# A change to a kernel

A Trainium2 kernel in Tile. Each change is traced through the code before it is run; then its result is given, and at the end why.

## The inputs

From the reference program:

~~~python
D_MODEL = 1024
BATCH = 1
SEQ = 256
DEPTH = 2
D_FF = 2816
EPS = 1e-6
Q_BLOCK = 128
NEG_INF = -1e30
MLA_HEADS = 8
MLA_NOPE_DIM = 64
MLA_ROPE_DIM = 32
MLA_V_DIM = 64
MLA_Q_RANK = 256
MLA_KV_RANK = 128
ROPE_BASE = 10000.0
DIFF_HEADS = 8
DIFF_HEAD_DIM = 32
POOL_WINDOWS = (2, 4, 8, 16)
POOL_GROUP = 128
POOL_WIDTH = POOL_GROUP * len(POOL_WINDOWS)
N_BRANCH = 3
BRANCH_WIDTH = 512
DIFF_QK = DIFF_HEADS * 2 * DIFF_HEAD_DIM
DIFF_V = DIFF_HEADS * 2 * DIFF_HEAD_DIM
GATE_WIDTH = N_BRANCH * D_MODEL
IN_SPLITS = (MLA_Q_RANK, MLA_KV_RANK, MLA_ROPE_DIM, DIFF_QK, DIFF_QK, DIFF_V, POOL_WIDTH, GATE_WIDTH)
IN_WIDTH = sum(IN_SPLITS)
kernel_name = "hybrid_mla_diffattn_pool_macaron"
~~~

The reference program's inputs, by name, type and shape:

~~~text
x: float32 [1, 256, 1024]
positions: int32 [1, 256]
ffn1_norm: float32 [2, 1024]
ffn1_w_gate: float32 [2, 1024, 2816]
ffn1_w_up: float32 [2, 1024, 2816]
ffn1_w_down: float32 [2, 2816, 1024]
mix_norm: float32 [2, 1024]
w_in: float32 [2, 1024, 5536]
mla_q_norm: float32 [2, 256]
mla_w_uq: float32 [2, 256, 768]
mla_kv_norm: float32 [2, 128]
mla_w_ukv: float32 [2, 128, 1024]
diff_lambda_q1: float32 [2, 32]
diff_lambda_k1: float32 [2, 32]
diff_lambda_q2: float32 [2, 32]
diff_lambda_k2: float32 [2, 32]
diff_subln: float32 [2, 64]
pool_w: float32 [2, 4, 128, 128]
pool_b: float32 [2, 4, 128]
pool_scale: float32 [2, 512]
w_branch: float32 [2, 3, 512, 1024]
w_out: float32 [2, 1024, 1024]
ffn2_norm: float32 [2, 1024]
ffn2_w_gate: float32 [2, 1024, 2816]
ffn2_w_up: float32 [2, 1024, 2816]
ffn2_w_down: float32 [2, 2816, 1024]
final_norm: float32 [1024]
~~~

## The kernel

This version passes the check below.

~~~python
import math
from contextlib import ExitStack
import numpy as np
import concourse.bass as bass
import concourse.tile as tile
from concourse import mybir
from concourse.masks import make_identity
from concourse._compat import with_exitstack
F32 = mybir.dt.float32
F32R = mybir.dt.float32r
I32 = mybir.dt.int32
AF = mybir.ActivationFunctionType
ALU = mybir.AluOpType
AX = mybir.AxisListType
P = 128
D = 1024
S = 256
DEPTH = 2
DFF = 2816
EPS = 1e-6
KD = D // P
KF = DFF // P
NH = 8
ROPE_HALF = 16
MLA_SCALE = 96.0 ** -0.5
DIFF_SCALE = 32.0 ** -0.5
NEG = -1e30
C_CQ, C_DQ, C_DK, C_DV, C_P, C_G = 0, 416, 928, 1440, 1952, 2464
SM_F1, SM_MX, SM_F2, SM_QN, SM_KVN, SM_SUB, SM_PB, SM_PS, SM_N = 0, 8, 16, 24, 26, 27, 28, 32, 36
SM_INV = SM_N * DEPTH
SM_RC = SM_INV + ROPE_HALF
SM_DS = SM_RC + 64
SM_SL = SM_DS + 4
SM_W = SM_SL + NH
def ffn_chunks():
    c = 0
    while c < DFF:
        n = min(512, DFF - c)
        yield c, n
        c += n
def plan():
    tiles = []
    def add(name, layer, k, nk, c, nc_):
        tiles.append((name, layer, k, nk, c, nc_))
    def ffn(layer, pre):
        for c, n in ffn_chunks():
            step = 4 if n == 512 else 8
            for w in ("gate", "up"):
                for k in range(0, KD, step):
                    add(f"{pre}_w_{w}", layer, k, step, c, n)
        for half in range(2):
            for k in range(0, KF, 4):
                add(f"{pre}_w_down", layer, k, min(4, KF - k), half * 512, 512)
    for l in range(DEPTH):
        ffn(l, "ffn1")
        for c, n in ((C_CQ, 416), (C_P, 512), (C_DQ, 512)):
            for k in (0, 4):
                add("w_in", l, k, 4, c, n)
        add("mla_w_uq", l, 0, 2, 0, 768)
        add("ukv", l, 0, 1, 0, 1024)
        for c in (C_DK, C_DV):
            for k in (0, 4):
                add("w_in", l, k, 4, c, 512)
        add("pool", l, 0, 4, 0, 128)
        for half in range(2):
            for i in range(3):
                for k in (0, 4):
                    add("w_in", l, k, 4, C_G + i * D + half * 512, 512)
        for half in range(2):
            for i in (2, 0, 1):
                add(f"w_branch{i}", l, 0, 4, half * 512, 512)
        for half in range(2):
            for k in (0, 4):
                add("w_out", l, k, 4, half * 512, 512)
        ffn(l, "ffn2")
    return tiles
@with_exitstack
def trunk(ctx, tc, x, xt, positions, wall, small, lamrow, fnorm, out):
    nc = tc.nc
    offs, off = {}, 0
    for t in plan():
        offs[t] = off
        off += P * t[3] * t[5]
    const = ctx.enter_context(tc.tile_pool(name="const", bufs=1))
    wp = ctx.enter_context(tc.tile_pool(name="wp", bufs=3))
    s8 = ctx.enter_context(tc.tile_pool(name="s8", bufs=1))
    tp = ctx.enter_context(tc.tile_pool(name="tp", bufs=2))
    sp = ctx.enter_context(tc.tile_pool(name="sp", bufs=4))
    pa = ctx.enter_context(tc.tile_pool(name="pa", bufs=4, space=bass.MemoryType.PSUM))
    pt = ctx.enter_context(tc.tile_pool(name="pt", bufs=3, space=bass.MemoryType.PSUM))
    po = ctx.enter_context(tc.tile_pool(name="po", bufs=1, space=bass.MemoryType.PSUM))
    def acc():
        return pa.tile([P, 512], F32, tag="acc", name="acc")
    def trp():
        return pt.tile([P, 512], F32, tag="tr", name="tr")
    def big(shape, dt, name):
        return s8.tile(shape, dt, tag="s8", name=name, bufs=7)
    def big2(shape, dt, name):
        return s8.tile(shape, dt, tag="y", name=name, bufs=3)
    h = const.tile([P, 2, D], F32, name="h")
    ident = const.tile([P, P], F32, name="ident")
    sm = const.tile([P, SM_W], F32, name="sm")
    mhalf = const.tile([P, 16], F32, name="mhalf")
    nc.scalar.dma_start(out=sm, in_=small)
    xT = s8.tile([P, KD, S], F32, tag="s8", name="xT", bufs=7)
    make_identity(nc, ident)
    nc.vector.memset(mhalf, -0.5)
    def col(l, at, n=1):
        return sm[:, l * SM_N + at:l * SM_N + at + n]
    def wsrc(spec):
        _, _, _, nk, _, n = spec
        return wall[offs[spec]:offs[spec] + P * nk * n].rearrange("(p k n) -> p k n", p=P, k=nk)
    def wraw(spec):
        raw = wp.tile([P, spec[3], spec[5]], F32, tag="raw", name="raw")
        nc.sync.dma_start(out=raw, in_=wsrc(spec))
        return raw
    def wsplit(spec):
        _, _, _, nk, _, n = spec
        raw = wp.tile([P, nk, n], F32, tag="raw", name="raw")
        hi = wp.tile([P, nk, n], F32R, tag="hi", name="hi")
        lo = wp.tile([P, nk, n], F32R, tag="lo", name="lo")
        first = offs[spec] < 4 * P * 2048
        step = 1 if first else nk
        for k in range(0, nk, step):
            ks = slice(k, k + step)
            nc.sync.dma_start(out=raw[:, ks], in_=wsrc(spec)[:, ks])
            if offs[spec] == 0 and k < 3:
                u.first(2 * k + 2)
            elif offs[spec] == P * 2048:
                nc.sync.dma_start(out=h[:, k // 2, k % 2 * 512:(k % 2 + 1) * 512],
                                  in_=x[k // 2 * P:(k // 2 + 1) * P, k % 2 * 512:(k % 2 + 1) * 512])
        fl = lambda a: a.rearrange("p k n -> p (k n)")
        rawf, hif, lof = fl(raw), fl(hi), fl(lo)
        step = n if first else nk * n // 2
        for k in range(0, nk * n, step):
            ks = slice(k, k + step)
            nc.scalar.copy(out=hif[:, ks], in_=rawf[:, ks])
            nc.vector.tensor_tensor(out=lof[:, ks], in0=rawf[:, ks], in1=hif[:, ks].bitcast(F32), op=ALU.subtract)
        return hi, lo
    def mm3(ps, lh, ll, rh, rl, start, stop):
        nc.tensor.matmul(ps, lhsT=lh, rhs=rh, start=start, stop=False)
        nc.tensor.matmul(ps, lhsT=lh, rhs=rl, start=False, stop=False)
        nc.tensor.matmul(ps, lhsT=ll, rhs=rh, start=False, stop=stop)
    def gemm_tokens(specs, xh, xl, n, before=None, tail=1):
        ps = [acc(), acc()]
        last = specs[-1][2] + specs[-1][3] - 1
        parts = [[s] for s in specs[:-tail]] + [specs[-tail:]]
        for part in parts:
            w = [(s[2] + j, hi[:, j, :], lo[:, j, :]) for s in part for hi, lo in (wsplit(s),) for j in range(s[3])]
            if before and part is parts[-1]:
                before()
            order = [(k, wh, wl, t) for k, wh, wl in w for t in range(2)]
            if part is parts[-1]:
                order.sort(key=lambda o: o[3])
            for k, wh, wl, t in order:
                tk = slice(t * P, (t + 1) * P)
                mm3(ps[t][:, :n], xh(k)[:, tk], xl(k)[:, tk], wh, wl, k == 0, k == last)
        return ps
    def rsqrt_mean(dst, src, n):
        nc.vector.tensor_scalar(out=dst, in0=src, scalar1=1.0 / n, scalar2=EPS, op0=ALU.mult, op1=ALU.add)
        nc.gpsimd.tensor_tensor(out=dst, in0=dst, in1=mhalf[:, :dst.shape[1]], op=ALU.pow)
    class Norm:
        def __init__(self, l, at):
            self.l, self.at = l, at
            self.hi = big([P, KD, S], F32R, "uhi")
            self.lo = big([P, KD, S], F32R, "ulo")
            self.ss = sp.tile([P, 2, 2], F32, tag="ss", name="ss", bufs=2)
        def half(self, n):
            for j in range(2):
                ps = trp()
                for i in range(2):
                    k = n * 4 + j * 2 + i
                    for t in range(2):
                        nc.tensor.transpose(
                            out=ps[:, (i * 2 + t) * P:(i * 2 + t + 1) * P],
                            in_=h[:, t, k * P:(k + 1) * P], identity=ident)
                for i in range(2):
                    k = n * 4 + j * 2 + i
                    g = col(self.l, self.at + k)
                    src = ps[:, i * S:(i + 1) * S]
                    nc.scalar.activation(out=self.hi[:, k, :], in_=src, func=AF.Identity, scale=g)
                    nc.vector.scalar_tensor_tensor(
                        out=self.lo[:, k, :], in0=src, scalar=g, in1=self.hi[:, k, :].bitcast(F32),
                        op0=ALU.mult, op1=ALU.subtract)
            self.squares(n)
        def first(self, k0):
            nc.sync.dma_start(out=xT[:, k0:k0 + 2], in_=xt[k0 * P:(k0 + 2) * P].rearrange("(k p) s -> p k s", p=P))
            for k in range(k0, k0 + 2):
                g = col(self.l, self.at + k)
                nc.vector.tensor_scalar(out=self.hi[:, k, :], in0=xT[:, k, :], scalar1=g, scalar2=None, op0=ALU.mult)
                nc.vector.scalar_tensor_tensor(out=self.lo[:, k, :], in0=xT[:, k, :], scalar=g,
                                               in1=self.hi[:, k, :].bitcast(F32), op0=ALU.mult, op1=ALU.subtract)
        def squares(self, n):
            for t in range(2):
                sq = tp.tile([P, 512], F32, tag="C", name="sq")
                nc.scalar.activation(out=sq, in_=h[:, t, n * 512:(n + 1) * 512], func=AF.Square,
                                     accum_out=self.ss[:, n, t:t + 1])
        def factor(self):
            self.r = sp.tile([P, 2], F32, tag="r", name="r", bufs=2)
            nc.vector.tensor_tensor(out=self.r, in0=self.ss[:, 0, :], in1=self.ss[:, 1, :], op=ALU.add)
            rsqrt_mean(self.r, self.r, D)
        def xh(self, k):
            return self.hi[:, k, :]
        def xl(self, k):
            return self.lo[:, k, :]
    def split_evac(hi, lo, src, scale=None):
        if scale is None:
            nc.scalar.copy(out=hi, in_=src)
            nc.vector.tensor_tensor(out=lo, in0=src, in1=hi.bitcast(F32), op=ALU.subtract)
        else:
            nc.scalar.activation(out=hi, in_=src, func=AF.Identity, scale=scale)
            nc.vector.scalar_tensor_tensor(out=lo, in0=src, scalar=scale, in1=hi.bitcast(F32),
                                           op0=ALU.mult, op1=ALU.subtract)
    def ffn(l, pre, u, following, midway=None):
        ghi = [big([P, 8, S], F32R, "ghi") for _ in range(3)]
        glo = [big2([P, 8, S], F32R, "glo") for _ in range(3)]
        for c, n in ffn_chunks():
            if c == 1024 and midway:
                midway(g[0][:, :2])
            step = 4 if n == 512 else 8
            ks = range(0, KD, step)
            pg = gemm_tokens([(f"{pre}_w_gate", l, k, step, c, n) for k in ks], u.xh, u.xl, n)
            if c == 0:
                if l == 0 and pre == "ffn1":
                    u.squares(0)
                    u.squares(1)
                u.factor()
            sg = [tp.tile([P, 512], F32, tag="B", name="sg") for _ in range(2)]
            for t in range(2):
                nc.scalar.activation(out=sg[t][:, :n], in_=pg[t][:, :n], func=AF.Silu, scale=u.r[:, t:t + 1])
            pu = gemm_tokens([(f"{pre}_w_up", l, k, step, c, n) for k in ks], u.xh, u.xl, n)
            g = [tp.tile([P, 512], F32, tag="A", name="g", bufs=4) for _ in range(2)]
            for t in range(2):
                nc.vector.scalar_tensor_tensor(out=g[t][:, :n], in0=pu[t][:, :n], scalar=u.r[:, t:t + 1],
                                               in1=sg[t][:, :n], op0=ALU.mult, op1=ALU.mult)
            for j in range(0, n // P, 2):
                ps = trp()
                for i in range(2):
                    for t in range(2):
                        nc.tensor.transpose(out=ps[:, (i * 2 + t) * P:(i * 2 + t + 1) * P],
                                            in_=g[t][:, (j + i) * P:(j + i + 1) * P], identity=ident)
                k = c // P + j
                split_evac(ghi[k // 8][:, k % 8:k % 8 + 2, :].rearrange("p k s -> p (k s)"),
                           glo[k // 8][:, k % 8:k % 8 + 2, :].rearrange("p k s -> p (k s)"), ps)
        nxt = following() if following else None
        for half in range(2):
            pd = gemm_tokens([(f"{pre}_w_down", l, k, min(4, KF - k), half * 512, 512) for k in range(0, KF, 4)],
                             lambda k: ghi[k // 8][:, k % 8, :], lambda k: glo[k // 8][:, k % 8, :], 512,
                             tail=1 if nxt else 2)
            for t in range(2):
                hs = h[:, t, half * 512:(half + 1) * 512]
                nc.vector.scalar_tensor_tensor(out=hs, in0=pd[t], scalar=0.5, in1=hs, op0=ALU.mult, op1=ALU.add)
            if nxt:
                nxt.half(half)
            elif l == DEPTH - 1 and pre == "ffn2":
                last_half(half)
        return nxt
    cosk = const.tile([P, 2, ROPE_HALF], F32, name="cosk")
    sink = const.tile([P, 2, ROPE_HALF], F32, name="sink")
    cosq = const.tile([P, 2, ROPE_HALF], F32, name="cosq")
    sinq = const.tile([P, 2, ROPE_HALF], F32, name="sinq")
    mask = const.tile([P, S], F32, name="mask")
    ndist = const.tile([P, 2, S], F32, name="ndist")
    neglam = const.tile([P, DEPTH], F32, name="neglam")
    subc = const.tile([P, DEPTH], F32, name="subc")
    groups = [(0, range(p, NH, 2), P) for p in range(2)]
    groups += [(1, range(p + 4 * j, p + 4 * j + 4, 2), S) for j in range(2) for p in range(2)]
    def tables(after):
        pi = sp.tile([P, 2], I32, tag="pi", name="pi", bufs=1)
        pr = tp.tile([P, S], I32, tag="C", name="pr")
        nc.gpsimd.tensor_copy(out=pi, in_=after.bitcast(I32))
        nc.gpsimd.tensor_copy(out=pr[:, :2], in_=after.bitcast(I32))
        nc.scalar.dma_start(out=pi, in_=positions.rearrange("b (t p) -> (b p) t", p=P))
        nc.scalar.dma_start(out=pr, in_=positions.broadcast_to([P, S]))
        part = big([P, 2, 2, S], F32, "part")
        ci = sp.tile([P, 2, 2], I32, tag="ci", name="ci", bufs=1)
        cf = sp.tile([P, 2, 2], F32, tag="cf", name="cf", bufs=1)
        ri = tp.tile([P, 2, S], I32, tag="C", name="ri")
        rf = tp.tile([P, 2, S], F32, tag="B", name="rf")
        for src, di, df in ((pi, ci, cf), (pr, ri, rf)):
            nc.vector.tensor_scalar(out=di[:, 0, :], in0=src, scalar1=12, scalar2=None, op0=ALU.arith_shift_right)
            nc.vector.tensor_scalar(out=di[:, 1, :], in0=src, scalar1=4095, scalar2=None, op0=ALU.bitwise_and)
            nc.vector.tensor_copy(out=df, in_=di)
        for t in range(2):
            nc.vector.tensor_scalar(out=part[:, t, 0, :], in0=rf[:, 0, :], scalar1=cf[:, 0, t:t + 1], scalar2=4096.0,
                                    op0=ALU.subtract, op1=ALU.mult)
            nc.vector.tensor_scalar(out=part[:, t, 1, :], in0=rf[:, 1, :], scalar1=cf[:, 1, t:t + 1], scalar2=None,
                                    op0=ALU.subtract)
            nc.vector.tensor_tensor(out=part[:, t, 0, :], in0=part[:, t, 0, :], in1=part[:, t, 1, :], op=ALU.add)
            nc.vector.scalar_tensor_tensor(out=ndist[:, t, :], in0=part[:, t, 0, :], scalar=-1.0, in1=part[:, t, 0, :],
                                           op0=ALU.mult, op1=ALU.min)
            nc.gpsimd.affine_select(out=ndist[:, t, :], in_=ndist[:, t, :], compare_op=ALU.is_ge, fill=-1e33,
                                    base=t * P, pattern=[[-1, S]], channel_multiplier=1)
        nc.gpsimd.memset(mask, 0.0)
        nc.gpsimd.affine_select(out=mask, in_=mask, compare_op=ALU.is_ge, fill=NEG,
                                base=P, pattern=[[-1, S]], channel_multiplier=1)
        pf = sp.tile([P, 2], F32, tag="pf", name="pf", bufs=1)
        nc.vector.tensor_copy(out=pf, in_=pi)
        ang = sp.tile([P, 2, ROPE_HALF], F32, tag="ang", name="ang", bufs=1)
        kk = sp.tile([P, 2, ROPE_HALF], F32, tag="kk", name="kk", bufs=1)
        for t in range(2):
            nc.vector.tensor_scalar(out=ang[:, t, :], in0=sm[:, SM_INV:SM_INV + ROPE_HALF], scalar1=pf[:, t:t + 1],
                                    scalar2=None, op0=ALU.mult)
        nc.vector.tensor_scalar(out=kk, in0=ang, scalar1=1.0 / (2.0 * math.pi), scalar2=12582912.0,
                                op0=ALU.mult, op1=ALU.add)
        nc.vector.tensor_scalar(out=kk, in0=kk, scalar1=-12582912.0, scalar2=None, op0=ALU.add)
        rest = 2.0 * math.pi
        for bits in (5, 13, 21, 40):
            c = math.floor(rest * 2.0 ** bits) / 2.0 ** bits if bits < 40 else rest
            rest -= c
            nc.vector.scalar_tensor_tensor(out=ang, in0=kk, scalar=-c, in1=ang, op0=ALU.mult, op1=ALU.add)
        lim = 3.1415925
        nc.vector.tensor_scalar(out=ang, in0=ang, scalar1=lim, scalar2=-lim, op0=ALU.min, op1=ALU.max)
        nc.scalar.activation(out=sink, in_=ang, func=AF.Sin)
        nc.scalar.activation(out=kk, in_=ang, func=AF.Abs)
        nc.vector.tensor_scalar(out=kk, in0=kk, scalar1=-1.0, scalar2=math.pi / 2, op0=ALU.mult, op1=ALU.add)
        nc.scalar.activation(out=cosk, in_=kk, func=AF.Sin)
        nc.vector.tensor_scalar(out=sinq, in0=sink, scalar1=MLA_SCALE, scalar2=None, op0=ALU.mult)
        nc.vector.tensor_scalar(out=cosq, in0=cosk, scalar1=MLA_SCALE, scalar2=None, op0=ALU.mult)
        lr = tp.tile([P, DEPTH, 4, 32], F32, tag="C", name="lr")
        nc.scalar.dma_start(out=lr.rearrange("p l f d -> p (l f d)"), in_=lamrow.broadcast_to([P, DEPTH * P]))
        lpr = tp.tile([P, DEPTH, 2, 32], F32, tag="C", name="lpr")
        nc.vector.tensor_tensor(out=lpr, in0=lr[:, :, 0::2, :], in1=lr[:, :, 1::2, :], op=ALU.mult)
        le = sp.tile([P, DEPTH, 2], F32, tag="le", name="le", bufs=1)
        nc.vector.tensor_reduce(out=le, in_=lpr, axis=AX.X, op=ALU.add)
        nc.scalar.activation(out=le, in_=le, func=AF.Exp)
        for l in range(DEPTH):
            li = 0.8 - 0.6 * math.exp(-0.3 * l)
            nc.vector.tensor_tensor(out=neglam[:, l:l + 1], in0=le[:, l, 1:2], in1=le[:, l, 0:1], op=ALU.subtract)
            nc.vector.tensor_scalar(out=neglam[:, l:l + 1], in0=neglam[:, l:l + 1], scalar1=-li, scalar2=None, op0=ALU.add)
            nc.vector.tensor_scalar(out=subc[:, l:l + 1], in0=col(l, SM_SUB), scalar1=1.0 - li, scalar2=None, op0=ALU.mult)
    def rope(eng, dst1, dst2, x1, x2, cos, sin, shape, out_shape=None):
        tmp = [sp.tile(shape, F32, tag="rt", name="rt", bufs=4) for _ in range(4)]
        eng.tensor_tensor(out=tmp[0], in0=x1, in1=cos, op=ALU.mult)
        eng.tensor_tensor(out=tmp[1], in0=x2, in1=sin, op=ALU.mult)
        eng.tensor_tensor(out=tmp[2], in0=x2, in1=cos, op=ALU.mult)
        eng.tensor_tensor(out=tmp[3], in0=x1, in1=sin, op=ALU.mult)
        b = [t.broadcast_to(out_shape) if out_shape else t for t in tmp]
        eng.tensor_tensor(out=dst1, in0=b[0], in1=b[1], op=ALU.subtract)
        eng.tensor_tensor(out=dst2, in0=b[2], in1=b[3], op=ALU.add)
    def mixing(l, u, following):
        wi = lambda c, n: [("w_in", l, k, 4, c, n) for k in (0, 4)]
        ps = gemm_tokens(wi(C_CQ, 416), u.xh, u.xl, 416)
        u.factor()
        dg = tp.tile([P, 2, P], F32, tag="C", name="dg")
        for t in range(2):
            nc.vector.tensor_scalar(out=dg[:, t, :], in0=ident, scalar1=u.r[:, t:t + 1], scalar2=None, op0=ALU.mult)
        prb = trp()
        nc.tensor.matmul(prb[:, :S], lhsT=ones, rhs=dg.rearrange("p t q -> p (t q)"), start=True, stop=True)
        rb = tp.tile([P, S], F32, tag="rb", name="rb", bufs=1)
        nc.vector.tensor_copy(out=rb, in_=prb[:, :S])
        sq2 = sp.tile([P, 2, 2], F32, tag="sq2", name="sq2", bufs=2)
        r2 = sp.tile([P, 2], F32, tag="r2", name="r2", bufs=2)
        nc.vector.tensor_tensor(out=r2, in0=u.r, in1=u.r, op=ALU.mult)
        for t in range(2):
            for i, (a, b) in enumerate(((0, 256), (256, 384))):
                sq = tp.tile([P, 512], F32, tag="C", name="sq")
                nc.scalar.activation(out=sq[:, :b - a], in_=ps[t][:, a:b], func=AF.Square,
                                     accum_out=sq2[:, t, i:i + 1])
            nc.vector.tensor_scalar(out=sq2[:, t, :], in0=sq2[:, t, :], scalar1=r2[:, t:t + 1], scalar2=None, op0=ALU.mult)
        nc.vector.tensor_scalar(out=sq2[:, :, 0], in0=sq2[:, :, 0], scalar1=1.0 / 256, scalar2=EPS, op0=ALU.mult, op1=ALU.add)
        nc.vector.tensor_scalar(out=sq2[:, :, 1], in0=sq2[:, :, 1], scalar1=1.0 / 128, scalar2=EPS, op0=ALU.mult, op1=ALU.add)
        sq2f = sq2.rearrange("p t i -> p (t i)")
        nc.gpsimd.tensor_tensor(out=sq2f, in0=sq2f, in1=mhalf[:, :4], op=ALU.pow)
        cs = []
        for t in range(2):
            nc.vector.tensor_scalar(out=sq2[:, t, :], in0=sq2[:, t, :], scalar1=u.r[:, t:t + 1], scalar2=None, op0=ALU.mult)
            c = tp.tile([P, 512], F32, tag="B", name="c")
            nc.vector.tensor_scalar(out=c[:, :256], in0=ps[t][:, :256], scalar1=sq2[:, t, 0:1], scalar2=None, op0=ALU.mult)
            nc.vector.tensor_scalar(out=c[:, 256:384], in0=ps[t][:, 256:384], scalar1=sq2[:, t, 1:2], scalar2=None, op0=ALU.mult)
            kr = sp.tile([P, 32], F32, tag="kr", name="kr", bufs=2)
            nc.vector.tensor_scalar(out=kr, in0=ps[t][:, 384:416], scalar1=u.r[:, t:t + 1], scalar2=None, op0=ALU.mult)
            krr = c[:, 384:512].rearrange("p (r d) -> p r d", r=4)
            rope(nc.gpsimd, krr[:, :, :16], krr[:, :, 16:], kr[:, :16], kr[:, 16:], cosk[:, t, :], sink[:, t, :], [P, 1, 16], [P, 4, 16])
            cs.append(c)
        cTh = tp.tile([P, 3, S], F32R, tag="cTh", name="cTh", bufs=1)
        cTl = tp.tile([P, 3, S], F32R, tag="cTl", name="cTl", bufs=1)
        q8 = big([P, 8, S], F32, "q8")
        k8 = big([P, 8, S], F32, "k8")
        qT, kT = q8[:96], k8[:96]
        d8 = big([P, 2, 4, S], F32, "d8")
        v8 = big([P, 2, 2, 512], F32, "v8")
        pp = big([P, 2, 4, S], F32, "pp")
        dqT, dkT = d8[:, 0], d8[:, 1]
        pT = pp[:, 0]
        def gemm_dims(c, evac):
            w = [wsplit(spec) for spec in wi(c, 512)]
            for j in range(2):
                ps = acc()
                for i in range(2):
                    m = j * 2 + i
                    for k in range(KD):
                        wh, wl = w[k // 4]
                        mm3(ps[:, i * S:(i + 1) * S], wh[:, k % 4, m * P:(m + 1) * P], wl[:, k % 4, m * P:(m + 1) * P],
                            u.xh(k), u.xl(k), k == 0, k == KD - 1)
                evac(j, ps.rearrange("p (i s) -> p i s", i=2))
        rbb = rb.rearrange("p (o s) -> p o s", o=1).broadcast_to([P, 2, S])
        def scaled(dst, const_):
            def evac(j, ps):
                for i in range(2):
                    nc.vector.scalar_tensor_tensor(out=dst[:, j * 2 + i, :], in0=ps[:, i, :], scalar=const_(j * 2 + i), in1=rb,
                                                   op0=ALU.mult, op1=ALU.mult)
            return evac
        yT = {}
        gemm_dims(C_P, scaled(pT, lambda j: 1.0))
        for j in range(2):
            ptr = trp()
            for i in range(2):
                for t in range(2):
                    nc.tensor.transpose(out=ptr[:, (i * 2 + t) * P:(i * 2 + t + 1) * P],
                                        in_=cs[t][:, (j * 2 + i) * P:(j * 2 + i + 1) * P], identity=ident)
            for i in range(2):
                src = ptr[:, i * S:(i + 1) * S]
                if j * 2 + i < 3:
                    split_evac(cTh[:, j * 2 + i, :], cTl[:, j * 2 + i, :], src, col(l, SM_QN + j * 2 + i))
                else:
                    for e, copy in enumerate((nc.scalar.copy, nc.vector.tensor_copy)):
                        copy(out=k8[64:96, 4 * e:4 * e + 4, :],
                             in_=src[64:96].rearrange("p (o s) -> p o s", o=1).broadcast_to([32, 4, S]))
        gemm_dims(C_DQ, scaled(dqT, lambda j: sm[:, SM_DS + j:SM_DS + j + 1]))
        qns = []
        uqh, uql = wsplit(("mla_w_uq", l, 0, 2, 0, 768))
        for t in range(2):
            cb = cosq[:, t:t + 1, :].broadcast_to([P, 4, 16])
            sb = sinq[:, t:t + 1, :].broadcast_to([P, 4, 16])
            for j in range(2):
                ps = acc()
                for k in range(2):
                    tk, cs_ = slice(t * P, (t + 1) * P), slice(j * 384, (j + 1) * 384)
                    mm3(ps[:, :384], cTh[:, k, tk], cTl[:, k, tk], uqh[:, k, cs_], uql[:, k, cs_], k == 0, k == 1)
                psv = ps[:, :384].rearrange("p (h d) -> p h d", d=96)
                qn = tp.tile([P, 4, 96], F32, tag="qn", name="qn", bufs=4)
                qns.append((t, j, qn))
                qr = sp.tile([P, 4, 32], F32, tag="qr", name="qr", bufs=2)
                nc.scalar.mul(out=qn[:, :, :64], in_=psv[:, :, :64], mul=MLA_SCALE)
                nc.vector.tensor_copy(out=qr, in_=psv[:, :, 64:])
                rope(nc.vector, qn[:, :, 64:80], qn[:, :, 80:], qr[:, :, :16], qr[:, :, 16:], cb, sb, [P, 4, 16])
        kvh, kvl = wsplit(("ukv", l, 0, 1, 0, 1024))
        for j in range(4):
            ps = acc()
            for i in range(2):
                m = j * 2 + i
                cs_ = slice(m * 64, (m + 1) * 64)
                mm3(ps[:64, i * S:(i + 1) * S], kvh[:, 0, cs_], kvl[:, 0, cs_], cTh[:, 2, :], cTl[:, 2, :], True, True)
            nc.vector.tensor_copy(out=kT[:64, 2 * j:2 * j + 2, :].rearrange("p i s -> p (i s)"), in_=ps[:64])
        for t in range(2):
            ps = acc()
            tk = slice(t * P, (t + 1) * P)
            mm3(ps, cTh[:, 2, tk], cTl[:, 2, tk], kvh[:, 0, 512:], kvl[:, 0, 512:], True, True)
            nc.scalar.copy(out=v8[:, 0, t, :], in_=ps)
        for t, j, qn in qns:
            ptr = trp()
            for i in range(4):
                nc.tensor.transpose(out=ptr[:96, i * P:(i + 1) * P], in_=qn[:, i, :], identity=ident)
            nc.vector.tensor_copy(out=qT[:, 4 * j:4 * j + 4, t * P:(t + 1) * P],
                                  in_=ptr[:96].rearrange("p (i q) -> p i q", i=4))
        def scores_mla(g):
            qt, hds, nk = groups[g]
            ps = trp()
            for i, hd in enumerate(hds):
                nc.tensor.matmul(ps[:, i * nk:(i + 1) * nk], lhsT=qT[:, hd, qt * P:(qt + 1) * P], rhs=kT[:, hd, :nk],
                                 start=True, stop=True)
            return ps
        def scores_diff(g, m):
            qt, hds, nk = groups[g]
            ps = trp()
            for i, hd in enumerate(hds):
                a = ((hd % 2) * 2 + m) * 32
                nc.tensor.matmul(ps[:, i * nk:(i + 1) * nk], lhsT=dqT[a:a + 32, hd // 2, qt * P:(qt + 1) * P],
                                 rhs=dkT[a:a + 32, hd // 2, :nk], start=True, stop=True)
            return ps
        def softmax(g, ps, bias, sums, slope):
            qt, hds, nk = groups[g]
            nh = len(hds)
            e = tp.tile([P, 512], F32, tag="A", name="e", bufs=4)
            mx = sp.tile([P, 4], F32, tag="mx", name="mx")
            for i in range(nh):
                sl = slice(i * nk, (i + 1) * nk)
                nc.vector.tensor_tensor_reduce(out=e[:, sl], in0=ps[:, sl], in1=bias, scale=-1.0, scalar=3e38,
                                               op0=ALU.add, op1=ALU.min, accum_out=mx[:, i:i + 1])
            if slope:
                nc.vector.tensor_tensor(out=mx[:, :nh], in0=mx[:, :nh], in1=sm[:, SM_SL + hds[0]:SM_SL + hds[-1] + 1:2],
                                        op=ALU.mult)
            for i, hd in enumerate(hds):
                sl = slice(i * nk, (i + 1) * nk)
                nc.scalar.activation(out=e[:, sl], in_=e[:, sl], func=AF.Exp, bias=mx[:, i:i + 1],
                                     scale=-(2.0 ** -(hd + 1)) if slope else -1.0, accum_out=sums[:, i:i + 1])
            return e
        def attend(g, e, v, o):
            qt, hds, nk = groups[g]
            ptr = trp()
            for j in range(4):
                nc.tensor.transpose(out=ptr[:, j * P:(j + 1) * P], in_=e[:, j * P:(j + 1) * P], identity=ident)
            eT = tp.tile([P, 512], F32, tag="C", name="eT")
            nc.vector.tensor_copy(out=eT, in_=ptr)
            nkt = nk // P
            for i, hd in enumerate(hds):
                for kt in range(nkt):
                    j = i * nkt + kt
                    nc.tensor.matmul(o[:, hd * 64:(hd + 1) * 64], lhsT=eT[:, j * P:(j + 1) * P],
                                     rhs=v[:, kt, hd * 64:(hd + 1) * 64], start=(kt == 0), stop=(kt == nkt - 1))
        def heads(ap):
            return ap.rearrange("p (h d) -> p h d", h=NH)
        def over64(ap):
            return ap.rearrange("p (h o) -> p h o", o=1).broadcast_to([P, NH, 64])
        def finish(branch, qt, o1, scale):
            y = yT[branch]
            ptr = trp()
            for j in range(4):
                nc.tensor.transpose(out=ptr[:, j * P:(j + 1) * P], in_=o1[:, j * P:(j + 1) * P], identity=ident)
            split_evac(y[:, 0, :, qt * P:(qt + 1) * P], y[:, 1, :, qt * P:(qt + 1) * P],
                       ptr.rearrange("p (j q) -> p j q", j=4), scale)
        def normalised(o, sums):
            rs = sp.tile([P, NH], F32, tag="rs", name="rs")
            nc.vector.reciprocal(out=rs, in_=sums)
            o1 = tp.tile([P, 512], F32, tag="B", name="o1")
            nc.vector.tensor_tensor(out=heads(o1), in0=heads(o), in1=over64(rs), op=ALU.mult)
            return o1
        yT[0] = big2([P, 2, 4, S], F32R, "y0")
        late = []
        for qt in range(2):
            o = po.tile([P, 512], F32, tag="o", name="o")
            sums = sp.tile([P, NH], F32, tag="sum", name="sums")
            for g in range(6):
                if groups[g][0] != qt:
                    continue
                _, hds, nk = groups[g]
                hs = slice(hds[0], hds[-1] + 1, 2)
                e = softmax(g, scores_mla(g), mask[:, S - nk:], sums[:, hs], False)
                attend(g, e, v8[:, 0], o)
            late.append((0, qt, normalised(o, sums), None))
            if qt == 1:
                finish(*late.pop(0))
        gemm_dims(C_DK, scaled(dkT, lambda j: 1.0))
        ps = gemm_tokens(wi(C_DV, 512), u.xh, u.xl, 512)
        for t in range(2):
            nc.scalar.activation(out=v8[:, 1, t, :], in_=ps[t], func=AF.Identity, scale=u.r[:, t:t + 1])
        finish(*late.pop(0))
        eng = nc.gpsimd
        for g in range(4):
            src = pT[:, g, :]
            for lev in range(g + 1):
                w = 1 << lev
                dst = pp[:, 1, (g % 2) * 2 + lev % 2, :]
                eng.tensor_tensor(out=dst[:, w:], in0=src[:, w:], in1=src[:, :S - w], op=ALU.add)
                eng.tensor_copy(out=dst[:, :w], in_=src[:, :w])
                src = dst
            w = 2 << g
            rc = sm[:, SM_RC + g * 16:SM_RC + (g + 1) * 16]
            eng.tensor_tensor(out=src[:, :16], in0=src[:, :16], in1=rc, op=ALU.mult)
            eng.tensor_tensor(out=pT[:, g, :16], in0=src[:, :16], in1=pT[:, g, :16], op=ALU.subtract)
            eng.tensor_scalar(out=src[:, 16:], in0=src[:, 16:], scalar1=1.0 / w, scalar2=None, op0=ALU.mult)
            eng.tensor_tensor(out=pT[:, g, 16:], in0=src[:, 16:], in1=pT[:, g, 16:], op=ALU.subtract)
        pw = wraw(("pool", l, 0, 4, 0, 128))
        yT[2] = big2([P, 2, 4, S], F32R, "y2")
        for j in range(2):
            ps = acc()
            for i in range(2):
                g = 2 * j + i
                nc.tensor.matmul(ps[:, i * S:(i + 1) * S], lhsT=pw[:, g, :], rhs=pT[:, g, :], start=True, stop=True)
            y = tp.tile([P, 2, S], F32, tag="C", name="yp")
            for i in range(2):
                g = 2 * j + i
                nc.vector.tensor_scalar(out=y[:, i, :], in0=ps[:, i * S:(i + 1) * S], scalar1=col(l, SM_PB + g),
                                        scalar2=col(l, SM_PS + g), op0=ALU.add, op1=ALU.mult)
            split_evac(yT[2][:, 0, 2 * j:2 * j + 2, :], yT[2][:, 1, 2 * j:2 * j + 2, :], y)
        yT[1] = big2([P, 2, 4, S], F32R, "y1")
        for qt in range(2):
            o = po.tile([P, 512], F32, tag="o", name="o")
            s0 = sp.tile([P, NH], F32, tag="sum", name="s0")
            s1 = sp.tile([P, NH], F32, tag="sum1", name="s1", bufs=2)
            for g in range(6):
                if groups[g][0] != qt:
                    continue
                _, hds, nk = groups[g]
                nh, sl2 = len(hds), slice(hds[0], hds[-1] + 1, 2)
                bs = ndist[:, qt, :nk]
                e0 = softmax(g, scores_diff(g, 0), bs, s0[:, sl2], True)
                e1 = softmax(g, scores_diff(g, 1), bs, s1[:, sl2], True)
                cf = sp.tile([P, 4], F32, tag="cfd", name="cfd")
                nc.vector.reciprocal(out=cf[:, :nh], in_=s1[:, sl2])
                nc.vector.scalar_tensor_tensor(out=cf[:, :nh], in0=s0[:, sl2], scalar=neglam[:, l:l + 1],
                                               in1=cf[:, :nh], op0=ALU.mult, op1=ALU.mult)
                for i in range(nh):
                    sl = slice(i * nk, (i + 1) * nk)
                    nc.vector.scalar_tensor_tensor(out=e0[:, sl], in0=e1[:, sl], scalar=cf[:, i:i + 1], in1=e0[:, sl],
                                                   op0=ALU.mult, op1=ALU.add)
                attend(g, e0, v8[:, 1], o)
            o1 = normalised(o, s0)
            sq = tp.tile([P, 512], F32, tag="C", name="sq")
            nc.vector.tensor_tensor(out=sq, in0=o1, in1=o1, op=ALU.mult)
            hs = sp.tile([P, NH], F32, tag="hs", name="hs")
            nc.vector.tensor_reduce(out=hs, in_=heads(sq), axis=AX.X, op=ALU.add)
            rsqrt_mean(hs, hs, 64)
            nc.gpsimd.tensor_tensor(out=heads(o1), in0=heads(o1), in1=over64(hs), op=ALU.mult)
            late.append((1, qt, o1, subc[:, l:l + 1]))
            if qt == 1:
                finish(*late.pop(0))
        rh = sp.tile([P, 2], F32, tag="rh", name="rh", bufs=2)
        nc.vector.tensor_scalar(out=rh, in0=u.r, scalar1=0.5, scalar2=None, op0=ALU.mult)
        gate = [big([P, 2, D], F32, "gate") for _ in range(3)]
        for half in range(2):
            for i in range(3):
                ps = gemm_tokens(wi(C_G + i * D + half * 512, 512), u.xh, u.xl, 512)
                for t in range(2):
                    nc.scalar.activation(out=gate[i][:, t, half * 512:(half + 1) * 512], in_=ps[t], func=AF.Tanh,
                                         scale=rh[:, t:t + 1])
        def merged(half):
            for j in range(2):
                ptr = trp()
                for i in range(2):
                    for t in range(2):
                        nc.tensor.transpose(out=ptr[:, (i * 2 + t) * P:(i * 2 + t + 1) * P],
                                            in_=m[:, half, t, (2 * j + i) * P:(2 * j + i + 1) * P], identity=ident)
                split_evac(mT[half][:, 0, 2 * j:2 * j + 2, :].rearrange("p k s -> p (k s)"),
                           mT[half][:, 1, 2 * j:2 * j + 2, :].rearrange("p k s -> p (k s)"), ptr, 0.5)
        m = big([P, 2, 2, 512], F32, "m")
        mT = big([P, 2, 4, S], F32R, "mT0"), big([P, 2, 4, S], F32R, "mT1")
        for half in range(2):
            for n, i in enumerate((2, 0, 1)):
                while n == 2 and late:
                    finish(*late.pop(0))
                ps = gemm_tokens([(f"w_branch{i}", l, 0, 4, half * 512, 512)],
                                 lambda k: yT[i][:, 0, k, :], lambda k: yT[i][:, 1, k, :], 512)
                if half and n == 0:
                    merged(0)
                for t in range(2):
                    mh = m[:, half, t, :]
                    gt = gate[i][:, t, half * 512:(half + 1) * 512]
                    if n == 0:
                        nc.vector.scalar_tensor_tensor(out=mh, in0=gt, scalar=1.0, in1=ps[t], op0=ALU.add, op1=ALU.mult)
                    else:
                        tmp = tp.tile([P, 512], F32, tag="C", name="tmp")
                        nc.vector.scalar_tensor_tensor(out=tmp, in0=gt, scalar=1.0, in1=ps[t], op0=ALU.add, op1=ALU.mult)
                        nc.vector.tensor_tensor(out=mh, in0=mh, in1=tmp, op=ALU.add)
        nxt = following()
        for half in range(2):
            ps = gemm_tokens([("w_out", l, k, 4, half * 512, 512) for k in (0, 4)],
                             lambda k: mT[k // 4][:, 0, k % 4, :], lambda k: mT[k // 4][:, 1, k % 4, :], 512,
                             (lambda: merged(1)) if half == 0 else None)
            for t in range(2):
                hs = h[:, t, half * 512:(half + 1) * 512]
                nc.vector.tensor_tensor(out=hs, in0=ps[t], in1=hs, op=ALU.add)
            nxt.half(half)
        return nxt
    ones = const.tile([P, P], F32, name="ones")
    nc.vector.memset(ones, 1.0)
    hf = {}
    def last_half(n):
        if n == 0:
            hf["fn"] = big([P, D], F32, "fn")
            nc.scalar.dma_start(out=hf["fn"], in_=fnorm.broadcast_to([P, D]))
            hf["ss"] = sp.tile([P, 2, 2], F32, tag="ss", name="ss", bufs=2)
            hf["o"] = big([P, 2, D], F32, "of")
            hf["r"] = sp.tile([P, 2], F32, tag="r", name="r", bufs=2)
        ss, o, r = hf["ss"], hf["o"], hf["r"]
        ns = slice(n * 512, (n + 1) * 512)
        for t in range(2):
            sq = tp.tile([P, 512], F32, tag="C", name="sq")
            nc.scalar.activation(out=sq, in_=h[:, t, ns], func=AF.Square, accum_out=ss[:, n, t:t + 1])
            rt, s_ = r[:, t:t + 1], ss[:, n, t:t + 1]
            nc.vector.tensor_tensor(out=o[:, t, ns], in0=h[:, t, ns], in1=hf["fn"][:, ns], op=ALU.mult)
            if n == 0:
                nc.vector.tensor_scalar(out=rt, in0=s_, scalar1=1.0 / D, scalar2=EPS, op0=ALU.mult, op1=ALU.add)
                continue
            nc.vector.scalar_tensor_tensor(out=rt, in0=s_, scalar=1.0 / D, in1=rt, op0=ALU.mult, op1=ALU.add)
            nc.gpsimd.tensor_tensor(out=rt, in0=rt, in1=mhalf[:, :1], op=ALU.pow)
            nc.vector.tensor_scalar(out=o[:, t, :512], in0=o[:, t, :512], scalar1=rt, scalar2=None, op0=ALU.mult)
            nc.sync.dma_start(out=out[t * P:(t + 1) * P, :512], in_=o[:, t, :512])
            nc.scalar.activation(out=o[:, t, 512:], in_=o[:, t, 512:], func=AF.Identity, scale=rt)
            nc.scalar.dma_start(out=out[t * P:(t + 1) * P, 512:], in_=o[:, t, 512:])
    u = Norm(0, SM_F1)
    u.first(0)
    for l in range(DEPTH):
        u = ffn(l, "ffn1", u, lambda: Norm(l, SM_MX), tables if l == 0 else None)
        u = mixing(l, u, lambda: Norm(l, SM_F2))
        u = ffn(l, "ffn2", u, (lambda: Norm(l + 1, SM_F1)) if l + 1 < DEPTH else None)
def packed_weights(inputs):
    arrays = {k: inputs[k] for k in ("ffn1_w_gate", "ffn1_w_up", "ffn1_w_down", "w_in", "mla_w_uq", "w_out",
                                     "ffn2_w_gate", "ffn2_w_up", "ffn2_w_down")}
    ukv = inputs["mla_w_ukv"].reshape(DEPTH, P, NH, 2, 64)
    arrays["ukv"] = ukv.transpose(0, 1, 3, 2, 4).reshape(DEPTH, P, 1024)
    arrays["pool"] = inputs["pool_w"].reshape(DEPTH, 4 * P, P)
    for i in range(3):
        arrays[f"w_branch{i}"] = inputs["w_branch"][:, i]
    parts = []
    for name, l, k, nk, c, n in plan():
        block = arrays[name][l, k * P:(k + nk) * P, c:c + n]
        parts.append(block.reshape(nk, P, n).transpose(1, 0, 2).reshape(-1))
    return np.concatenate(parts)
def packed_small(inputs):
    small = np.zeros((P, SM_W), np.float32)
    for l in range(DEPTH):
        b = l * SM_N
        for at, name in ((SM_F1, "ffn1_norm"), (SM_MX, "mix_norm"), (SM_F2, "ffn2_norm"), (SM_QN, "mla_q_norm"),
                         (SM_KVN, "mla_kv_norm"), (SM_PB, "pool_b"), (SM_PS, "pool_scale")):
            v = inputs[name][l].reshape(-1, P)
            small[:, b + at:b + at + v.shape[0]] = v.T
        small[:64, b + SM_SUB] = inputs["diff_subln"][l]
        small[64:, b + SM_SUB] = inputs["diff_subln"][l]
    small[:, SM_INV:SM_INV + ROPE_HALF] = np.float32(10000.0) ** (-np.arange(ROPE_HALF, dtype=np.float32) / ROPE_HALF)
    for j in range(4):
        small[:64, SM_DS + j] = np.float32(DIFF_SCALE) * np.float32(2.0) ** (2 * j + 1)
        small[64:, SM_DS + j] = np.float32(DIFF_SCALE) * np.float32(2.0) ** (2 * j + 2)
    small[:, SM_SL:SM_SL + NH] = np.float32(2.0) ** -np.arange(1, NH + 1)
    for g in range(4):
        small[:, SM_RC + g * 16:SM_RC + (g + 1) * 16] = np.float32(1) / np.minimum(np.arange(16) + 1, 2 << g).astype(np.float32)
    return small
def kernel(**inputs):
    import concourse.bacc as bacc
    from concourse.bass_utils import run_bass_kernel_spmd
    inputs = {k: np.asarray(v) for k, v in inputs.items()}
    arrays = {
        "x": np.ascontiguousarray(inputs["x"].reshape(S, D)),
        "xt": np.ascontiguousarray(inputs["x"].reshape(S, D).T),
        "positions": np.ascontiguousarray(inputs["positions"].reshape(1, S)),
        "wall": packed_weights(inputs),
        "small": packed_small(inputs),
        "lamrow": np.concatenate([inputs[f"diff_lambda_{n}"][l] for l in range(DEPTH) for n in ("q1", "k1", "q2", "k2")]).reshape(1, -1),
        "fnorm": np.ascontiguousarray(inputs["final_norm"].reshape(1, D)),
    }
    nc = bacc.Bacc("TRN2", target_bir_lowering=False, num_devices=1)
    aps = [nc.dram_tensor(k, a.shape, mybir.dt.from_np(a.dtype), kind="ExternalInput").ap() for k, a in arrays.items()]
    out = nc.dram_tensor("out", (S, D), F32, kind="ExternalOutput").ap()
    with tile.TileContext(nc) as tc:
        trunk(tc, *aps, out)
    r = run_bass_kernel_spmd(nc, [arrays], core_ids=[0])
    return r.results[0]["out"].reshape(1, S, D)
~~~

## The check

Each version is built for the chip and then run in the instruction-level simulator with its race detector on. The run must end, and the outputs must be finite and agree with the reference within bounds. A version can fail by a data race, a semaphore race, a deadlock, NaN or inf, wrong values, a read of memory that it has not written, or a refusal by the build. The simulator fills memory that was never written with NaN and refuses most reads of bytes that still belong to an earlier tile. Tile gives a tile its slot at its first write; tiles of one tag take their slots in the order in which the code first writes them, while other ready work may be reordered; a deadlock over slots is found when the kernel is built.

## Change 1, to the kernel above

~~~diff
--- before.py
+++ after.py
@@ -124,11 +124,14 @@
         for k in range(0, nk, step):
             ks = slice(k, k + step)
             nc.sync.dma_start(out=raw[:, ks], in_=wsrc(spec)[:, ks])
-            if offs[spec] == 0 and k < 3:
-                u.first(2 * k + 2)
-            elif offs[spec] == P * 2048:
+            if first and offs[spec] + k * P * 512 < 7 * P * 512:
+                u.first(offs[spec] // (P * 512) + k + 1)
+            elif P * 512 * 7 <= offs[spec] + k * P * 512 < P * 512 * 11:
+                k_ = k
+                k = offs[spec] // (P * 512) + k - 7
                 nc.sync.dma_start(out=h[:, k // 2, k % 2 * 512:(k % 2 + 1) * 512],
                                   in_=x[k // 2 * P:(k // 2 + 1) * P, k % 2 * 512:(k % 2 + 1) * 512])
+                k = k_
         fl = lambda a: a.rearrange("p k n -> p (k n)")
         rawf, hif, lof = fl(raw), fl(hi), fl(lo)
         step = n if first else nk * n // 2
@@ -184,8 +187,8 @@
                         op0=ALU.mult, op1=ALU.subtract)
             self.squares(n)
         def first(self, k0):
-            nc.sync.dma_start(out=xT[:, k0:k0 + 2], in_=xt[k0 * P:(k0 + 2) * P].rearrange("(k p) s -> p k s", p=P))
-            for k in range(k0, k0 + 2):
+            for k in (k0,):
+                nc.sync.dma_start(out=xT[:, k, :], in_=xt[k * P:(k + 1) * P])
                 g = col(self.l, self.at + k)
                 nc.vector.tensor_scalar(out=self.hi[:, k, :], in0=xT[:, k, :], scalar1=g, scalar2=None, op0=ALU.mult)
                 nc.vector.scalar_tensor_tensor(out=self.lo[:, k, :], in0=xT[:, k, :], scalar=g,
~~~

### Trace

1. The diff, hunk by hunk.
- Hunk 1 (in `wsplit`): the hook after each weight slab load. The old code ran `u.first(2 * k + 2)` on the tile at offset 0 and the four `h` loads on the tile at `P * 2048`. The new code indexes by slab, `offs[spec] // (P * 512) + k`, and runs `u.first(index + 1)` below 7 and an `h` load from 7 to 10. It touches `xT`, `hi`, `lo`, `h` and the sync queue.
- Hunk 2 (in `Norm.first`): one 128-row slab of `xt` per call instead of two. It touches `xT[:, k, :]`, `hi[:, k, :]`, `lo[:, k, :]` and `sm`.
- No pool, tag, tile shape or PSUM bank changes.

2. Slab numbering. `plan()` begins with `ffn(0, "ffn1")`, c = 0, n = 512, step 4: gate k=0, gate k=4, up k=0, up k=4. Each tile holds `P * 4 * 512 = P * 2048` elements, so the offsets in slab units are 0, 4, 8, 12. `first = offs[spec] < 4 * P * 2048` means below 16 slabs, so exactly these four tiles have `first` true and step 1.

3. Are all eight k slabs of `hi` and `lo` still produced? `u.first(0)` before the loop now writes only k = 0.
- Gate tile 0, k = 0..3: indices 0, 1, 2, 3 give `u.first(1)`, `(2)`, `(3)`, `(4)`.
- Gate tile 1 (slab offset 4), k = 0, 1, 2: indices 4, 5, 6 give `u.first(5)`, `(6)`, `(7)`.
- Gate tile 1, k = 3: index 7 is not below 7, so no call.

The set is 0..7, each once. For the order against readers: the matmuls on gate tile 0 read k 0..3, traced after `wsplit` of that tile, when 0..4 are written. Those on gate tile 1 read 4..7, traced after its `wsplit`, when `u.first(7)` is in. This closes with `for part in parts`, which traces `wsplit` before `mm3`.

4. Shapes in hunk 2. The destination `xT[:, k, :]` is [128, 256]; the source `xt[k * P:(k + 1) * P]` is 128 rows of 256. At k = 7 the rows are 896..1023 of 1024, in bounds. The same F32 on both sides needs no cast, so the sync queue may carry it, by the Trainium skill's DMA page. The two vector instructions keep their operands. Nothing is wrong there.

5. Does the reuse of `k` inside the loop spoil anything? `ks = slice(k, k + step)` is taken before, `k_` saves the value and `k = k_` restores it; the `for` iterator assigns afresh anyway. Later loops rebind `k`. It is harmless.

6. Can a later weight tile fall into the `elif`? That needs an index of 7..10. Later tiles begin at slab 16 or above, so neither branch fires, and `u.first` is not called on a later `u`.

7. Where are the four `h` loads issued now? The index minus 7 gives the load number.
- Index 7, gate tile 1, k = 3: number 0, `h[:, 0, 0:512]` from x rows 0..127.
- Index 8, up tile 0, k = 0: number 1, `h[:, 0, 512:1024]`.
- Index 9, up tile 0, k = 1: number 2, `h[:, 1, 0:512]` from rows 128..255.
- Index 10, up tile 0, k = 2: number 3, `h[:, 1, 512:1024]`.
- Index 11, up tile 0, k = 3: nothing.

The contents and indices match the old ones. Three of the four have moved from the gate tiles to the first up tile.

8. Who reads `h` first, and is that after the up tile? In `ffn`, for c = 0, the order of the code is:
- `pg = gemm_tokens([(f"{pre}_w_gate", ...)])`, which runs `wsplit` on gate tiles 0 and 1;
- `if l == 0 and pre == "ffn1": u.squares(0); u.squares(1)`;
- `u.factor()`, then the Silu activations;
- `pu = gemm_tokens([(f"{pre}_w_up", ...)])`, which runs `wsplit` on the up tiles.

`squares(n)` issues `nc.scalar.activation(out=sq, in_=h[:, t, n * 512:(n + 1) * 512], func=AF.Square, accum_out=self.ss[:, n, t:t + 1])`. By hand:
- n = 0, t = 0: reads `h[:, 0, 0:512]`, written at index 7. Good.
- n = 0, t = 1: reads `h[:, 1, 0:512]`, whose load is traced at index 9, later in the code.
- n = 1, t = 0: reads `h[:, 0, 512:1024]`, load at index 8, later.
- n = 1, t = 1: reads `h[:, 1, 512:1024]`, load at index 10, later.

Three of the four reads precede their only writer in the traced order.

9. Could the scheduler put the loads in front of the reads? Dependencies follow the order of the trace: the read comes first and the load second, so the pair is a write-after-read, and the load must be held until the Square is done. Reordering of ready work cannot turn it round. Does any other line fill `h` earlier? `h` is `const.tile([P, 2, D], ...)`; no memset touches it, and `first` reads `xt` into `xT`, not `h`. The next writers are the residual updates at the end of `ffn`. So bytes of `h` not yet written are read on every schedule.

10. Consequence. The `const` pool has one slot for `h` and no earlier tile to lend it data, so those bytes are the never-written fill, NaN. The Square for n = 0, t = 1 reads them; if the reads went through, `ss[:, 0, 1]`, `ss[:, 1, 0]` and `ss[:, 1, 1]` would become NaN, `factor()` would sum them, and both columns of `r` would be NaN. `sg`, `g` and everything after would follow. The cause and the first event is the read itself, at the second Square.

11. Remaining places. The sync queue's order around the up tile gains only loads. The held-back loads wait for Squares that depend on index 7 and on no later load, so there is no cycle and no deadlock. No race appears, since the write-after-read pair is tracked.

12. Weighing. Slab coverage, shapes and loop variables hold. The fault is the move of three `h` loads past `u.squares(0)` and `u.squares(1)`; it is certain on every schedule and is met early in the run. The forecast is a read of memory never written; the NaN that would appear next is its effect, so E is the nearest alternative.

Verdict before the run: it reads memory that it has not written, or goes out of bounds (chance of passing: 2 in 100).

### Result

The version read memory that it had not written, or went out of bounds.

~~~text
RuntimeError: Attempt to read data for sbuf tensor h_79 (id: 6) accessed memory that's uninitialized
~~~

## Why change 1 failed

Another version passed the same check. Against the failing version (the hunks that bear on the fault; 2 others are left out):

~~~diff
--- before.py
+++ after.py
@@ -124,14 +125,8 @@
         for k in range(0, nk, step):
             ks = slice(k, k + step)
             nc.sync.dma_start(out=raw[:, ks], in_=wsrc(spec)[:, ks])
-            if first and offs[spec] + k * P * 512 < 7 * P * 512:
-                u.first(offs[spec] // (P * 512) + k + 1)
-            elif P * 512 * 7 <= offs[spec] + k * P * 512 < P * 512 * 11:
-                k_ = k
-                k = offs[spec] // (P * 512) + k - 7
-                nc.sync.dma_start(out=h[:, k // 2, k % 2 * 512:(k % 2 + 1) * 512],
-                                  in_=x[k // 2 * P:(k // 2 + 1) * P, k % 2 * 512:(k % 2 + 1) * 512])
-                k = k_
+            if opening:
+                opening.pop(0)()
         fl = lambda a: a.rearrange("p k n -> p (k n)")
         rawf, hif, lof = fl(raw), fl(hi), fl(lo)
         step = n if first else nk * n // 2
@@ -223,15 +217,17 @@
             step = 4 if n == 512 else 8
             ks = range(0, KD, step)
             pg = gemm_tokens([(f"{pre}_w_gate", l, k, step, c, n) for k in ks], u.xh, u.xl, n)
+            up = [(f"{pre}_w_up", l, k, step, c, n) for k in ks]
+            pu = gemm_tokens(up, u.xh, u.xl, n) if opening else None
             if c == 0:
-                if l == 0 and pre == "ffn1":
+                if pu:
                     u.squares(0)
                     u.squares(1)
                 u.factor()
             sg = [tp.tile([P, 512], F32, tag="B", name="sg") for _ in range(2)]
             for t in range(2):
                 nc.scalar.activation(out=sg[t][:, :n], in_=pg[t][:, :n], func=AF.Silu, scale=u.r[:, t:t + 1])
-            pu = gemm_tokens([(f"{pre}_w_up", l, k, step, c, n) for k in ks], u.xh, u.xl, n)
+            pu = pu or gemm_tokens(up, u.xh, u.xl, n)
             g = [tp.tile([P, 512], F32, tag="A", name="g", bufs=4) for _ in range(2)]
             for t in range(2):
                 nc.vector.scalar_tensor_tensor(out=g[t][:, :n], in0=pu[t][:, :n], scalar=u.r[:, t:t + 1],
@@ -674,6 +670,10 @@
             nc.scalar.dma_start(out=out[t * P:(t + 1) * P, 512:], in_=o[:, t, 512:])
     u = Norm(0, SM_F1)
     u.first(0)
+    opening += [lambda k=k: u.first(k) for k in range(1, KD)]
+    opening += [lambda t=t, n=n: nc.sync.dma_start(out=h[:, t, n * 512:(n + 1) * 512],
+                                                   in_=x[t * P:(t + 1) * P, n * 512:(n + 1) * 512])
+                for n in range(2) for t in range(2)]
     for l in range(DEPTH):
         u = ffn(l, "ffn1", u, lambda: Norm(l, SM_MX), tables if l == 0 else None)
         u = mixing(l, u, lambda: Norm(l, SM_F2))
~~~

The rule comes from the message and the checker's stated rules: bytes of a tile must be written before they are read.

The failing hook issues the `h` loads at slab indices 7 to 10. Gate tile 1 covers 4 to 7, so only load 0, `h[:, 0, 0:512]`, is traced with the gate weights. The other three are traced in the first up tile, indices 8, 9 and 10. But `u.squares(0)` and `u.squares(1)` stand after the gate `gemm_tokens` and before the up one. Three of their four reads of `h` therefore precede the load that first writes those bytes, and Tile orders each load after the read. The message names `h_79`, not the instruction; likely it is the Square at n = 0, t = 1.

In the passing kernel `elif offs[spec] == P * 2048:` issued all four loads inside gate tile 1.

The repair fills `opening` with seven `u.first` calls and then four loads. Eight gate slabs pop eight entries and three remain, so `pu = gemm_tokens(up, u.xh, u.xl, n) if opening else None` traces the up weights before `if pu:` reaches the squares. The late loads now precede the reads, which cures the fault.

On a chip (not run) three Squares would read stale SBUF bytes, and `u.r` would be wrong: real harm by the code's order.

The trace in hindsight. The forecast was right. Step 8 decided it: it set the slab index of each load beside the order of `squares` and the up `gemm_tokens`, and found three reads ahead of their writer. Step 9 closed the way out, since the scheduler cannot turn a traced read-then-write round.

Recounted: tile offsets 0, 4, 8, 12 slabs; `u.first` at 0 to 7 once each; loads at 7, 8, 9, 10; three of four reads early; both columns of `u.r` affected. All agree with the code.

No step that the verdict rests on is false; only the words "their only writer" in step 8 should read "their first writer", since the residual updates named in step 9 write `h` later. The result settles the open question of whether the read itself or the NaN after it is met first: the message reports the read. No second fault was named.

To carry over. When loads are spread over later weight slabs, list which weight tile's trace each load now falls in, and check that every reader of the destination is traced after that load.
